# A change to a kernel

A Trainium2 kernel in raw Bass. Each change is traced through the code before it is run; then its result is given, and at the end why.

## The inputs

From the reference program:

~~~python
D_MODEL = 2048
BATCH = 1
SEQ = 256
DEPTH = 1
BRANCH_WIDTH = 1024
N_BRANCHES = 3
BLOCK_Q = 128
NORM_EPS = 1e-6
DA_HEADS = 8
DA_HEAD_DIM = 64
DA_V_DIM = 2 * DA_HEAD_DIM
ML_HEADS = 4
ML_QK_DIM = 128
ML_V_DIM = 256
ML_CONV = 4
ML_CHUNK = 64
ML_QK_WIDTH = 2 * ML_HEADS * ML_QK_DIM
DSA_HEADS = 8
DSA_LATENT = 256
DSA_V_DIM = 128
IDX_HEADS = 16
IDX_DIM = 64
IDX_TOPK_MAX = 256
IN_SPLITS = (
    DA_HEADS * 2 * DA_HEAD_DIM,
    DA_HEADS * 2 * DA_HEAD_DIM,
    DA_HEADS * DA_V_DIM,
    BRANCH_WIDTH,
    ML_QK_WIDTH,
    ML_HEADS * ML_V_DIM,
    2 * ML_HEADS,
    BRANCH_WIDTH,
    BRANCH_WIDTH,
    DSA_HEADS * DSA_LATENT,
    DSA_LATENT,
    IDX_HEADS * IDX_DIM,
    IDX_DIM,
    IDX_HEADS,
    BRANCH_WIDTH,
    N_BRANCHES * D_MODEL,
)
N_IN = sum(IN_SPLITS)
kernel_name = "hybrid_diffattn_mlstm_dsa_gated"
_drawn_inputs = setup_inputs
def setup_inputs(seed: int = 0) -> dict:
    key = jax.random.key(seed)
    ks = jax.random.split(key, 16)
    nrm = jax.random.normal
    f32 = jnp.float32
    x = nrm(ks[0], (BATCH, SEQ, D_MODEL), f32)
    pre_norm_g = 1.0 + 0.02 * nrm(ks[1], (DEPTH, D_MODEL), f32)
    w_in = nrm(ks[2], (DEPTH, D_MODEL, N_IN), f32) * (D_MODEL ** -0.5)
    da_lambda = 0.1 * nrm(ks[3], (DEPTH, 4, DA_HEAD_DIM), f32)
    da_norm_g = 1.0 + 0.02 * nrm(ks[4], (DEPTH, DA_V_DIM), f32)
    ml_conv_w = nrm(ks[5], (DEPTH, ML_CONV, ML_QK_WIDTH), f32) * (ML_CONV ** -0.5)
    ml_conv_b = 0.02 * nrm(ks[6], (DEPTH, ML_QK_WIDTH), f32)
    base = jnp.stack([jnp.zeros((ML_HEADS,), f32), jnp.linspace(3.0, 6.0, ML_HEADS, dtype=f32)])
    ml_gate_b = base[None] + 0.1 * nrm(ks[7], (DEPTH, 2, ML_HEADS), f32)
    ml_norm_g = 1.0 + 0.02 * nrm(ks[8], (DEPTH, ML_V_DIM), f32)
    dsa_kv_norm_g = 1.0 + 0.02 * nrm(ks[9], (DEPTH, DSA_LATENT), f32)
    dsa_ik_norm_g = 1.0 + 0.02 * nrm(ks[10], (DEPTH, IDX_DIM), f32)
    dsa_w_uv = nrm(ks[11], (DEPTH, DSA_HEADS, DSA_LATENT, DSA_V_DIM), f32) * (DSA_LATENT ** -0.5)
    w_branch = nrm(ks[12], (DEPTH, N_BRANCHES, BRANCH_WIDTH, D_MODEL), f32) * (BRANCH_WIDTH ** -0.5)
    w_out = nrm(ks[13], (DEPTH, D_MODEL, D_MODEL), f32) * (D_MODEL ** -0.5)
    post_norm_g = 1.0 + 0.02 * nrm(ks[14], (DEPTH, D_MODEL), f32)
    return {"x": x, "pre_norm_g": pre_norm_g, "w_in": w_in, "da_lambda": da_lambda,
            "da_norm_g": da_norm_g, "ml_conv_w": ml_conv_w, "ml_conv_b": ml_conv_b,
            "ml_gate_b": ml_gate_b, "ml_norm_g": ml_norm_g, "dsa_kv_norm_g": dsa_kv_norm_g,
            "dsa_ik_norm_g": dsa_ik_norm_g, "dsa_w_uv": dsa_w_uv, "w_branch": w_branch,
            "w_out": w_out, "post_norm_g": post_norm_g}
def setup_inputs(seed=0):
    import zlib
    import numpy as np
    out = dict(_drawn_inputs(seed))
    spreads = {}
    factors = {'da_lambda': 8.0,
     'da_norm_g': 4.81,
     'ml_conv_b': 8.0,
     'ml_norm_g': 7.666,
     'dsa_kv_norm_g': 8.0,
     'dsa_ik_norm_g': 3.815,
     'post_norm_g': 3.942}
    for name, (base, spread) in spreads.items():
        noise = np.random.default_rng([zlib.crc32(name.encode()), seed]).standard_normal(out[name].shape)
        drawn = base * np.exp(spread * noise) if base else spread * noise
        out[name] = __import__('jax').numpy.asarray(drawn.astype(out[name].dtype))
    for name, factor in factors.items():
        out[name] = (out[name] * factor).astype(out[name].dtype)
    return out
~~~

## The kernel

This version passes the check below. Parts that the changes do not touch are left out, as marked.

~~~python
import math
from contextlib import ExitStack
import concourse.bass as bass
from concourse import mybir
F32 = mybir.dt.float32
F32R = mybir.dt.float32r
ALU = mybir.AluOpType
ACT = mybir.ActivationFunctionType
AX = mybir.AxisListType
P = 128
D_MODEL = 2048
SEQ = 256
TILES = SEQ // P
KT = D_MODEL // P
WIDTH = 1024
YT = WIDTH // P
BRANCHES = 3
EPS = 1e-6
LAM_INIT = 0.8 - 0.6 * math.exp(0.0)
DA_HEADS, DA_DIM, DA_V = 8, 64, 128
ML_HEADS, ML_QK, ML_V, ML_CONV = 4, 128, 256, 4
DSA_HEADS, DSA_LATENT, DSA_V = 8, 256, 128
IDX_HEADS, IDX_DIM, TOPK = 16, 64, SEQ // 4
COL_A = 0
COL_ML_QKV = 4096
COL_ML_IF = 6144
COL_ML_OZ = 6152
COL_DSA_Q = 8200
COL_DSA_KV = 10248
COL_IQ = 10504
COL_IK = 11528
COL_DSA_Z = 11608
COL_GATES = 12632
KV0, IK0, IW0, IF0, SMALL = 0, 256, 320, 336, 344
X_LOADS = 8
X_COLS = D_MODEL // X_LOADS
GROUP = 512
UNIT_KT = 2
RING = 4
AHEAD = 4
FULL_UNITS = KT // UNIT_KT
HALF_UNITS = YT // UNIT_KT
IDX_TURNS = 2
IQ_TURN = 2
LATE = SEQ - TOPK
MASKED = -1e38
TAKEN = -3e38
class Part:
    def __init__(self, unit0, group0, turns, units, groups):
        self.unit0, self.group0, self.turns, self.units, self.groups = unit0, group0, turns, units, groups
    def unit(self, i, k):
        return i * self.units + (self.unit0 + k)
    def group(self, i, k):
        return i * self.groups + (self.group0 + k)
    def next(self, turns, units, groups):
        return Part(self.unit0 + self.turns * self.units, self.group0 + self.turns * self.groups,
                    turns, units, groups)
PA0 = Part(0, 0, 1, 2 * FULL_UNITS, 2)
FIRST = [(g, u) for u in range(2) for g in range(2)] + [(g, u) for g in range(2) for u in range(2, FULL_UNITS)]
PS = PA0.next(1, FULL_UNITS, 1)
PA1 = PS.next(1, 2 * FULL_UNITS, 2)
PA = PA1.next(2, 2 * FULL_UNITS, 2)
PB = PA.next(4, 2 * FULL_UNITS, 2)
PC = PB.next(4, 2 * FULL_UNITS, 2)
PAIR_UNITS = FULL_UNITS + HALF_UNITS
PP = [PC.next(4, PAIR_UNITS, 2)]
PV = PP[0].next(1, 2, 2)
PP.append(PV.next(4, PAIR_UNITS, 2))
PP.append(PP[1].next(4, PAIR_UNITS, 2))
PO = PP[2].next(1, 4 * FULL_UNITS, 4)
ALL_UNITS = PO.unit0 + PO.units
LAST_KEPT = RING
def landed_count(part, i, k):
    use = (part.unit0 + k) // RING
    small0, small1 = PS.unit0 // RING, PA1.unit0 // RING
    small_uses = min(max(use + 1 - small0, 0), small1 - small0)
    return i * (16 * part.units // RING) + (16 * (use + 1) + 32 * small_uses)
def unit_width(part, k):
    return SMALL if PS.unit0 <= part.unit0 + k < PA1.unit0 else GROUP
class Steps:
    def __init__(self, engine, sem):
        self.engine, self.sem, self.base, self.k, self.per, self.i = engine, sem, 0, 0, 0, 0
    def enter(self, i, per):
        self.base, self.i, self.per, self.k = self.base + self.k, i, per, 0
    def leave(self, turns):
        assert self.k == self.per, (self.k, self.per)
        self.base, self.k, self.per, self.i = self.base + turns * self.per, 0, 0, 0
    def step(self, instruction):
        self.k += 1
        instruction.then_inc(self.sem, 1)
        self.engine.wait_ge(self.sem, self.i * self.per + (self.base + self.k))
def build(nc, x, pre_norm_g, w_in, da_lambda, da_norm_g, ml_conv_w, ml_conv_b, ml_gate_b, ml_norm_g,
          dsa_kv_norm_g, dsa_ik_norm_g, dsa_w_uv, w_branch, w_out, post_norm_g, out):
    with ExitStack() as ctx:
        def sb(name, shape, dt=F32):
            return ctx.enter_context(nc.sbuf_tensor(name, shape, dt))
        def sem(name):
            return ctx.enter_context(nc.semaphore(name))
# ... lines 99 to 103 left out
        area0 = sb("area0", [P, TILES, 4096])
        area1 = sb("area1", [P, TILES, 4096])
        yhi = sb("yhi", [P, YT, SEQ], F32R)
        ylo = sb("ylo", [P, YT, SEQ], F32R)
# ... lines 108 to 112 left out
        ident = sb("ident", [P, P])
# ... lines 114 to 148 left out
        def view(base, at, *shape):
            n = 1
            for s in shape:
                n *= s
            flat = base[:, at:at + n]
            if len(shape) == 2:
                return flat.rearrange("p (a b) -> p a b", a=shape[0])
            if len(shape) == 3:
                return flat.rearrange("p (a b c) -> p a b c", a=shape[0], b=shape[1])
            return flat
        early = mixed[:, :, :].rearrange("p t n -> p (t n)")
        x_sb = mixed
# ... lines 161 to 202 left out
        dsa_s = view(scratch, 1152, 3 * P)
        dsa_sig = view(scratch, 1536, TILES, P)
        yb_T = [view(room0, 0, 4, SEQ), view(scratch, 768, 4, SEQ)]
        yc_T = [view(area0[:, c, :], 2048, 4, SEQ) for c in range(2)]
        MERGED_AT = {7: (0,), 8: (1,), 9: (2, 3), 10: (4,), 11: (5,)}
        merged_T = [view(area0[:, c // 2, :], 1024 * (c % 2), 4, SEQ) for c in range(3)]
        out_sb = area0[:, :, 0:D_MODEL]
        x_again = area0[:, :, D_MODEL:2 * D_MODEL]
        post_g = area1[:, 0, D_MODEL:2 * D_MODEL]
        stream = [[ctx.enter_context(nc.psum_tensor(f"stream{g}{t}", [P, GROUP], F32)) for t in range(TILES)]
                  for g in range(2)]
        M = [ctx.enter_context(nc.psum_tensor(f"mixer{n}", [P, GROUP], F32)) for n in range(4)]
        x_banks = [M[1], M[2], M[0], M[1], M[3], M[2], M[0], M[1]]
        def x_bank(k):
            return M[3] if k == 1 else x_banks[k // 2]
        def out_pair(g):
            return (PP[2].group0 + g) % 2
        iq_group0 = PC.group0 + 2 * IQ_TURN
        iq_banks = [stream[(iq_group0 + j // 2) % 2][j % 2] for j in range(4)]
        x_landed = [None] + [sem(f"x_landed{n}") for n in range(1, X_LOADS)]
        x_first = [sem(f"x_first{j}") for j in range(UNIT_KT)]
        rows_landed, g_landed = sem("rows_landed"), sem("g_landed")
        consts_landed = sem("consts_landed")
        half_landed = [sem(f"half_landed{n}") for n in range(2)]
# ... lines 227 to 229 left out
        end_landed = sem("end_landed")
# ... lines 231 to 233 left out
        units_done = sem("units_done")
# ... lines 235 to 240 left out
        xhi_ready, xlo_ready = sem("xhi_ready"), sem("xlo_ready")
# ... lines 242 to 261 left out
        y_turned, yhi_ready, ylo_ready = sem("y_turned"), sem("yhi_ready"), sem("ylo_ready")
# ... lines 263 to 270 left out
        dsa_out, dsa_y, dsa_tz = sem("dsa_out"), sem("dsa_y"), sem("dsa_tz")
        merged_turned, merged_psum, y_psum = sem("merged_turned"), sem("merged_psum"), sem("y_psum")
# ... lines 273 to 276 left out
        ROW_OUT = D_MODEL // GROUP
        x_d = x[0].rearrange("(t p) d -> p t d", p=P)
# ... lines 279 to 284 left out
        def _(sp):
            def load_group(units, part, i, k0, source, col, ahead=False, waited=False):
                for u in range(units):
                    k = k0 + u
                    slot = (part.unit0 + k) % RING
                    if not (waited and u == 0):
                        sp.wait_ge(wlo_ready, part.unit(i, k) - RING + 1 + (ahead and u == units - 1))
                    sp.dma_start(raw[:, slot, :, :],
                                 source[:, UNIT_KT * u:UNIT_KT * (u + 1), bass.ds(col, GROUP)]
                                 ).then_inc(raw_landed[slot], 16)
            def load_small(u):
                slot = (PS.unit0 + u) % RING
                sp.wait_ge(wlo_ready, PS.unit(0, u) - RING + 1)
                for at, col, n in ((KV0, COL_DSA_KV, DSA_LATENT), (IK0, COL_IK, IDX_DIM + IDX_HEADS),
                                   (IF0, COL_ML_IF, 2 * ML_HEADS)):
                    sp.dma_start(raw[:, slot, :, at:at + n],
                                 w_in_d[:, UNIT_KT * u:UNIT_KT * (u + 1), col:col + n]
                                 ).then_inc(raw_landed[slot], 16)
            def load_x(n):
                part_of_x = slice(n * X_COLS, (n + 1) * X_COLS)
                sp.dma_start(x_sb[:, :, part_of_x], x_d[:, :, part_of_x]).then_inc(x_landed[n], 16)
            def load_first(k, halves=(slice(None),)):
                g, u = FIRST[k]
                if k >= RING:
                    sp.wait_ge(wlo_ready, k - RING + 1)
                for j in halves:
                    sp.dma_start(raw[:, k % RING, j, :],
                                 w_in_d[:, UNIT_KT * u:UNIT_KT * (u + 1),
                                        COL_A + g * GROUP:COL_A + (g + 1) * GROUP][:, j, :]
                                 ).then_inc(half_landed[k] if j == 0 else raw_landed[k % RING], 16)
            for j in range(UNIT_KT):
                sp.dma_start(x_sb[:, :, j * P:(j + 1) * P], x_d[:, :, j * P:(j + 1) * P]).then_inc(x_first[j], 16)
                load_first(0, (j,))
            load_first(1, (0, 1))
            load_x(1)
            load_first(2)
            load_first(3)
            for k in range(4, 2 * FULL_UNITS):
                if k < X_LOADS + 2:
                    load_x(k - 2)
                load_first(k)
            sp.dma_start(rows[0:32, :], ml_conv_w[0].rearrange("j (b d) -> (j b) d", d=P)).then_inc(rows_landed, 16)
            sp.dma_start(rows[32:40, :], ml_conv_b[0].rearrange("(b d) -> b d", d=P)).then_inc(rows_landed, 16)
            for to, of in ((lam_in[:, :, :].rearrange("p a b -> p (a b)"), da_lambda[0].rearrange("a b -> (a b)")),
                           (da_g[:, :], da_norm_g[0]), (ml_g[:, :], ml_norm_g[0]), (kv_g[:, :], dsa_kv_norm_g[0]),
                           (ik_g[:, :], dsa_ik_norm_g[0]), (gate_b[:, :], ml_gate_b[0].rearrange("a b -> (a b)"))):
                sp.dma_start(to, of.partition_broadcast(P)).then_inc(consts_landed, 16)
            for u in range(FULL_UNITS):
                load_small(u)
# ... lines 334 to 349 left out
            for b in range(BRANCHES):
                if b == 1:
                    for g in range(2):
                        slot = (PV.unit0 + g) % RING
                        sp.wait_ge(wlo_ready, PV.unit0 + g - RING + 1)
                        for c in range(2):
                            if c == 1:
                                sp.wait_ge(uv_landed, 16 * (g + 1))
                            sp.dma_start(raw[:, slot, c, :].rearrange("p (h v) -> p h v", v=P),
                                         dsa_w_uv[0, 4 * g:4 * g + 4, c * P:(c + 1) * P].rearrange("h p v -> p h v")
# ... lines 360 to 364 left out
                    load_group(HALF_UNITS, PP[b], i, FULL_UNITS, w_branch_d[b], i * GROUP, waited=True)
            for i in range(PP[2].turns):
                load_group(FULL_UNITS, PP[2], i, 0, w_in_d, i * GROUP + (COL_GATES + 2 * D_MODEL), ahead=True)
                if i == 0:
                    sp.wait_ge(ylo_ready, 13)
                if i < TILES:
                    sp.dma_start(x_again[:, i, :], x_d[:, i, :]).then_inc(end_landed, 16)
                if i == TILES:
                    sp.dma_start(post_g, post_norm_g[0].partition_broadcast(P)).then_inc(end_landed, 16)
                load_group(HALF_UNITS, PP[2], i, FULL_UNITS, w_branch_d[2], i * GROUP, waited=True)
            for g in range(ROW_OUT):
                load_group(FULL_UNITS, PO, 0, g * FULL_UNITS, w_out_d, g * GROUP)
            for t in range(TILES):
                for g in range(ROW_OUT):
                    columns = slice(g * GROUP, (g + 1) * GROUP)
                    sp.wait_ge(y_dve, t * ROW_OUT + g + 1)
                    sp.dma_start(out_d[:, t, columns], out_sb[:, t, columns]).then_inc(stored, 16)
            sp.wait_ge(stored, 16 * TILES * ROW_OUT)
        @block.gpsimd
        def _(pool):
# ... lines 385 to 404 left out
            def fetch_da(at, n):
                nc.gpsimd.tensor_copy((da_q, da_k, da_v)[n], area0[:, :, bass.ds(at + n * WIDTH, P)]
                                      ).then_inc(da_v_fetched if n == 2 else da_fetched, 1)
            def put_da(at):
                nc.gpsimd.tensor_tensor(da_sq, da_o, da_o, ALU.mult).then_inc(da_pool, 1)
                nc.gpsimd.tensor_copy(area0[:, :, bass.ds(at, P)], da_o).then_inc(da_pool, 1)
# ... lines 411 to 452 left out
            def fetch_iw(at):
                nc.gpsimd.tensor_copy(iw_pair, small[:, :, bass.ds(at, 2)]).then_inc(iw_fetched, 1)
# ... lines 455 to 466 left out
        def _(act):
            def round_unit(part, i, k):
                n = k + AHEAD
                slot = (part.unit0 + n) % RING
                width = unit_width(part, n)
                act.wait_ge(raw_landed[slot], landed_count(part, i, n))
                if part.unit0 + n >= RING:
                    act.wait_ge(units_done, part.unit(i, n) - RING + 1)
                nc.scalar.activation(whi[:, slot, :, 0:width], raw[:, slot, :, 0:width], ACT.Copy
                                     ).then_inc(whi_ready, 1)
            def take_group(part, i, k_end, bank_pair, to, width=GROUP):
                act.wait_ge(units_done, part.unit(i, k_end))
                for t in range(TILES):
                    nc.scalar.activation(to[t], stream[bank_pair][t][:, 0:width], ACT.Copy, scale=rstdx[:, t:t + 1]
                                         ).then_inc(banks_free, 1)
            nc.scalar.dma_start(rows_g[:, :], pre_norm_g[0].rearrange("(b d) -> b d", d=P)).then_inc(g_landed, 16)
            act.wait_ge(cols_turned, 1)
            nc.scalar.activation(cols[:, 40:56], M[0][:, 0:KT], ACT.Copy).then_inc(cols_ready, 1)
            act.wait_ge(cols_ready, 1)
            def x_high(k):
                nc.scalar.activation(xhi[:, k, :], x_bank(k)[:, (k % 2) * SEQ:(k % 2 + 1) * SEQ], ACT.Copy,
                                     scale=cols[:, 40 + k:41 + k]).then_inc(xhi_ready, 1)
            def round_half(u, j):
                act.wait_ge(raw_landed[u] if j else half_landed[u], 16)
                nc.scalar.activation(whi[:, u, j, :], raw[:, u, j, :], ACT.Copy
                                     ).then_inc(whi_ready if j else half_whi, 1)
# ... lines 493 to 496 left out
            for j in range(2):
                round_half(1, j)
            for b in range(1, 8):
                round_unit(PA0, 0, b + 1 - AHEAD)
                act.wait_ge(x_turned, b + 2)
                for k in range(2 * b, 2 * b + 2):
                    x_high(k)
            def square_x(t):
                nc.scalar.activation(area1[:, t, 0:D_MODEL], x_sb[:, t, :], ACT.Square,
                                     accum_out=ssx[:, t:t + 1]).then_inc(ssx_ready, 1)
            def take_da(part, i, g, of_turn):
                take_group(part, i, (g + 1) * FULL_UNITS, (part.group0 + g) % 2,
                           [area0[:, t, bass.ds(i * 2 * GROUP + (of_turn * 2 + g) * GROUP, GROUP)]
                            for t in range(TILES)])
            for u in range(9 - AHEAD, 10):
                round_unit(PA0, 0, u)
                if u in (6, 7):
                    square_x(u - 6)
# ... lines 515 to 618 left out
            def gates(part, i, n0):
                act.wait_ge(units_done, part.unit(i, FULL_UNITS))
                act.wait_ge(prod_ready, i * 2 + (2 * n0 + 2))
                for t in range(TILES):
                    nc.scalar.activation(sig[:, t, :], stream[part.group0 % 2][t][:, :], ACT.Tanh,
                                         scale=half_rstdx[:, t:t + 1]).then_inc(gate_tanh, 1)
            with act.Fori(0, IDX_TURNS) as i:
                for v in range(PAIR_UNITS):
# ... lines 627 to 636 left out
                    if v == FULL_UNITS - 1:
                        gates(PP[0], i, 0)
            nc.scalar.activation(chi[:, :, :], cT, ACT.Copy).then_inc(chi_ready, 1)
            with act.Fori(IDX_TURNS, PP[0].turns) as i:
                for v in range(PAIR_UNITS):
                    round_unit(PP[0], i, v)
                    if v == FULL_UNITS - 1:
                        gates(PP[0], i, 0)
            def round_y(n, turned, blocks=range(4)):
                for b in blocks:
                    act.wait_ge(y_turned, 4 * n + b + 1)
                    nc.scalar.activation(yhi[:, 2 * b:2 * b + 2, :], turned[b // 2][:, 2 * (b % 2):2 * (b % 2) + 2, :],
                                         ACT.Copy).then_inc(yhi_ready, 1)
            act.wait_ge(units_done, PV.unit0)
            round_y(0, yb_T)
            for g in range(2):
                round_unit(PV, 0, g)
                act.wait_ge(units_done, PV.unit0 + g + 1)
                for t in range(TILES):
                    nc.scalar.activation(dsa_v[:, t, g * GROUP:(g + 1) * GROUP], stream[(PV.group0 + g) % 2][t][:, :],
                                         ACT.Copy).then_inc(v_taken, 1)
            with act.Fori(0, PP[1].turns) as i:
                for v in range(PAIR_UNITS):
# ... lines 660 to 662 left out
                    if u == 2:
                        act.wait_ge(dsa_negmax, h * 2 + 2)
                        for t, a, n in ((0, 0, P), (1, P, 2 * P)):
                            nc.scalar.activation(dsa_s[:, a:a + n], dsa_s[:, a:a + n], ACT.Exp,
                                                 bias=dsa_negmax_c[:, t:t + 1], accum_out=dsa_sum_c[:, t:t + 1]
                                                 ).then_inc(dsa_exp, 1)
                        act.wait_ge(dsa_y, h * 2 + 1)
                        nc.scalar.activation(dsa_sig, area0[:, :, bass.ds(h * P + 3 * WIDTH, P)], ACT.Tanh,
                                             scale=0.5).then_inc(dsa_tz, 1)
                    if u == 3:
                        act.wait_ge(dsa_pT_psum, h + 1)
                        nc.scalar.activation(dsa_pT, M[2][:, 0:3 * P], ACT.Copy).then_inc(dsa_pT_ready, 1)
                    if v == FULL_UNITS - 1:
                        gates(PP[1], i, 4)
            act.wait_ge(units_done, PP[2].unit0)
            round_y(1, yc_T, range(3))
            def merged_high(b):
                if b < 6:
                    act.wait_ge(merged_turned, b // 2 + 1)
                    turned = merged_T[b // 2][:, 2 * (b % 2):2 * (b % 2) + 2, :]
                else:
                    act.wait_ge(merged_psum, b - 5)
                    turned = M[b % 4][:, :].rearrange("p (k s) -> p k s", k=2)
                nc.scalar.activation(xhi[:, 2 * b:2 * b + 2, :], turned, ACT.Copy).then_inc(merged_hi, 1)
            for i in range(PP[2].turns - 1):
                for v in range(PAIR_UNITS):
                    round_unit(PP[2], i, v)
                    if i == 0 and v == 0:
                        act.wait_ge(y_psum, 1)
                        nc.scalar.activation(yhi[:, 6:8, :], M[3][:, :].rearrange("p (k s) -> p k s", k=2),
                                             ACT.Copy).then_inc(yhi_ready, 1)
                    if v == FULL_UNITS - 1:
                        gates(PP[2], i, 8)
            for v in range(PAIR_UNITS):
# ... lines 697 to 699 left out
                if v >= FULL_UNITS - 1:
                    act.wait_ge(units_done, PP[2].unit(PP[2].turns - 1, FULL_UNITS))
                    for b in MERGED_AT[v]:
                        merged_high(b)
# ... lines 704 to 725 left out
        def _(dve):
            steps = Steps(dve, dve_step)
            def turn_block(to, of, n):
                p, c = n // 4, n % 4
                return nc.vector.transpose(to[c * 32:(c + 1) * 32, :, :, p * 32:(p + 1) * 32],
                                           of[p * 32:(p + 1) * 32, :, :, c * 32:(c + 1) * 32])
            def split_unit(part, i, k):
                n = k + AHEAD
                slot = (part.unit0 + n) % RING
                width = unit_width(part, n)
                dve.wait_ge(whi_ready, part.unit(i, n) + 1)
                nc.vector.tensor_tensor(wlo[:, slot, :, 0:width], raw[:, slot, :, 0:width],
                                        whi[:, slot, :, 0:width].bitcast(F32), ALU.subtract).then_inc(wlo_ready, 1)
# ... lines 739 to 748 left out
            def x_low(k):
                dve.wait_ge(xhi_ready, k + 1)
                nc.vector.scalar_tensor_tensor(xlo[:, k, :], x_bank(k)[:, (k % 2) * SEQ:(k % 2 + 1) * SEQ],
                                               cols[:, 40 + k:41 + k], xhi[:, k, :].bitcast(F32),
                                               ALU.mult, ALU.subtract).then_inc(xlo_ready, 1)
            def split_half(u, j):
                dve.wait_ge(whi_ready if j else half_whi, u + 1)
                nc.vector.tensor_tensor(wlo[:, u, j, :], raw[:, u, j, :], whi[:, u, j, :].bitcast(F32),
                                        ALU.subtract).then_inc(wlo_ready if j else half_wlo, 1)
            for j in range(2):
                x_low(j)
                split_half(0, j)
            for j in range(2):
                split_half(1, j)
            for b in range(1, 8):
                split_unit(PA0, 0, b + 1 - AHEAD)
                dve.wait_ge(xhi_ready, 2 * b + 2)
                for k in range(2 * b, 2 * b + 2):
                    x_low(k)
            for u in range(9 - AHEAD, 9):
                split_unit(PA0, 0, u)
            dve.wait_ge(ssx_ready, 2)
            nc.vector.tensor_scalar(rstdx, ssx, 1.0 / D_MODEL, EPS, ALU.mult, ALU.add).then_inc(msx_ready, 1)
            dve.wait_ge(stdx_ready, 1)
            nc.vector.reciprocal(rstdx, rstdx).then_inc(rstdx_ready, 1)
            dve.wait_ge(rstdx_ready, 1)
            nc.vector.tensor_scalar(half_rstdx, rstdx, 0.5, None, ALU.mult).then_inc(rstdx_ready, 1)
            for u in range(9, 2 * FULL_UNITS):
                split_unit(PA0, 0, u)
# ... lines 778 to 827 left out
            def turn_qk(h, blocks):
                dve.wait_ge(da_fetched, 2 * h + 2)
                for n in blocks:
                    last = turn_block(da_qkT.rearrange("p n (t s) -> p n t s", t=TILES), da_qk, n)
                if n == 15:
                    last.then_inc(da_turned, 1)
# ... lines 834 to 902 left out
            def take_iq(g):
                for j in range(4):
                    if j < 3:
                        dve.wait_ge(iq_block, 3 * g + j + 1)
                    else:
                        dve.wait_ge(units_done, PC.unit(IQ_TURN, (g + 1) * FULL_UNITS))
                    nc.vector.tensor_reduce(iqT[g][:, j, TOPK:], iq_banks[j][:, 0:2 * LATE].rearrange("p (a s) -> p s a", a=2),
                                            AX.X, ALU.add).then_inc(iq_taken, 1)
                nc.vector.memset(spare[0], 0.0).then_inc(banks_free, TILES)
# ... lines 912 to 995 left out
            def gate_branch(part, i, n0):
                dve.wait_ge(units_done, part.unit(i, PAIR_UNITS))
                dve.wait_ge(gate_tanh, i * 2 + (2 * n0 + 4))
                for t in range(TILES):
                    columns = mixed[:, t, bass.ds(i * GROUP, GROUP)]
                    nc.vector.scalar_tensor_tensor(prod[:, t, :] if n0 else columns, sig[:, t, :], 1.0,
                                                   stream[(part.group0 + 1) % 2][t][:, :], ALU.add, ALU.mult
                                                   ).then_inc(prod_ready, 1)
                if n0:
                    for t in range(TILES):
                        dve.wait_ge(prod_ready, i * 2 + (2 * n0 + t + 3))
                        columns = mixed[:, t, bass.ds(i * GROUP, GROUP)]
                        nc.vector.tensor_tensor(columns, columns, prod[:, t, :], ALU.add).then_inc(mixed_added, 1)
            def turn_yb(n):
                c = n // 16
                last = turn_block(yb_T[c].rearrange("p k (t s) -> p k t s", t=TILES),
                                  area1[:, :, 3 * WIDTH + c * 512:3 * WIDTH + (c + 1) * 512].rearrange(
                                      "p t (k d) -> p k t d", d=P), n % 16)
                if n % 16 == 15:
                    last.then_inc(y_turned, 2)
# ... lines 1016 to 1038 left out
            def turn_q(h, blocks):
                dve.wait_ge(dsa_fetched, h + 1)
                for n in blocks:
                    last = turn_block(dsa_qT.rearrange("p k (t s) -> p k t s", t=TILES),
                                      dsa_q.rearrange("p t (k d) -> p k t d", d=P), n)
                if n == 15:
                    last.then_inc(dsa_turned, 1)
            def carry_wait():
                nc.vector.tensor_copy(wait_carrier, causal[:, 0:1])
# ... lines 1048 to 1070 left out
                    gate_branch(PP[0], i, 0)
                steps.leave(1)
            dve.wait_ge(prod_ready, 2 + 2 * PP[0].turns)
            def split_y(n, turned, blocks=range(4)):
                for b in blocks:
                    of = (turned[b // 2][:, 2 * (b % 2):2 * (b % 2) + 2, :] if turned else
                          M[3][:, :].rearrange("p (k s) -> p k s", k=2))
                    dve.wait_ge(yhi_ready, 4 + 4 * n + b + 1)
                    nc.vector.tensor_tensor(ylo[:, 2 * b:2 * b + 2, :], of,
                                            yhi[:, 2 * b:2 * b + 2, :].bitcast(F32), ALU.subtract
                                            ).then_inc(ylo_ready, 1)
            split_y(0, yb_T)
            for g in range(2):
                split_unit(PV, 0, g)
            dve.wait_ge(ylo_ready, 9)
            steps.step(nc.vector.tensor_scalar(select, idx_acc, 0.5 * (MASKED + TAKEN), MASKED, ALU.is_gt, ALU.mult))
            steps.step(nc.vector.tensor_tensor(select, select, causal[:, :], ALU.min))
            steps.step(nc.vector.tensor_copy(select[0:TOPK, 0:P], causal[0:TOPK, 0:P]))
            def turn_yc(i, n):
                if n == 0:
                    dve.wait_ge(dsa_y, 4 * i + 5)
                columns = slice(3 * WIDTH + i * 256, 3 * WIDTH + (i + 1) * 256)
                last = turn_block(yc_T[i // 2][:, 2 * (i % 2):2 * (i % 2) + 2, :].rearrange(
                                      "p k (t s) -> p k t s", t=TILES),
                                  area0[:, :, columns].rearrange("p t (k d) -> p k t d", d=P), n)
                if n == 15:
                    last.then_inc(y_turned, 1)
            for i in range(PP[1].turns):
                steps.enter(0, 2 * 4)
                for v in range(PAIR_UNITS):
                    split_unit(PP[1], i, v)
                    s, u = v // 6, v % 6
                    h = i * 2 + s
                    if i > 0 and v < 8:
                        for n in range(2):
                            turn_yc(i - 1, 2 * v + n)
                    if u in (3, 5) and h < DSA_HEADS - 1:
                        turn_q(h + 1, range(8) if u == 3 else range(8, 16))
                    if u == 1:
# ... lines 1110 to 1123 left out
                    if u == 4:
                        dve.wait_ge(dsa_out, h + 1)
                        for t in range(TILES):
                            nc.vector.scalar_tensor_tensor(area0[:, t, bass.ds(h * P + 3 * WIDTH, P)],
                                                           M[3][:, t * P:(t + 1) * P], dsa_rsum_c[:, t:t + 1],
                                                           dsa_sig[:, t, :], ALU.mult, ALU.mult).then_inc(dsa_y, 1)
                gate_branch(PP[1], i, 4)
                steps.leave(1)
            split_y(1, yc_T, range(3))
            def turn_mixed(c, n):
                if n == 0:
                    dve.wait_ge(mixed_added, 2 * (PP[1].turns + c + 1))
                last = turn_block(merged_T[c].rearrange("p k (t s) -> p k t s", t=TILES),
                                  mixed[:, :, c * GROUP:(c + 1) * GROUP].rearrange("p t (k d) -> p k t d", d=P), n)
                if n == 15:
                    last.then_inc(merged_turned, 1)
            dve.wait_ge(mixed_added, 2 * PP[1].turns)
            for i in range(PP[2].turns - 1):
                for v in range(PAIR_UNITS):
                    split_unit(PP[2], i, v)
                    if i == 0 and v == 1:
                        split_y(1, None, (3,))
                    if i > 0 and v < 8:
                        for n in range(2):
                            turn_mixed(i - 1, 2 * v + n)
                gate_branch(PP[2], i, 8)
            def merged_low(b):
                dve.wait_ge(merged_hi, b + 1)
                turned = (merged_T[b // 2][:, 2 * (b % 2):2 * (b % 2) + 2, :] if b < 6
                          else M[b % 4][:, :].rearrange("p (k s) -> p k s", k=2))
                nc.vector.tensor_tensor(xlo[:, 2 * b:2 * b + 2, :], turned,
                                        xhi[:, 2 * b:2 * b + 2, :].bitcast(F32), ALU.subtract).then_inc(merged_lo, 1)
            for v in range(PAIR_UNITS):
                split_unit(PP[2], PP[2].turns - 1, v)
# ... lines 1158 to 1164 left out
            def take_out(g, t):
                columns = slice(g * GROUP, (g + 1) * GROUP)
                dve.wait_ge(out_ss, TILES * g + t + 1)
                nc.vector.tensor_tensor(out_sb[:, t, columns], stream[out_pair(g)][t][:, :], post_g[:, columns],
                                        ALU.mult).then_inc(out_taken, 1)
# ... lines 1170 to 1197 left out
        def _(pe):
# ... lines 1199 to 1215 left out
            def multiply_early(k, j):
                high, low = whi[:, k, j, :], wlo[:, k, j, :]
                pe.wait_ge(xhi_ready, j + 1)
                pe.wait_ge(whi_ready if j else half_whi, k + 1)
                for t in range(TILES):
                    nc.tensor.matmul(stream[k][t][:, :], xhi[:, j, t * P:(t + 1) * P], high, start=j == 0, stop=False)
                pe.wait_ge(xlo_ready, j + 1)
                for t in range(TILES):
                    nc.tensor.matmul(stream[k][t][:, :], xlo[:, j, t * P:(t + 1) * P], high, start=False, stop=False)
                pe.wait_ge(wlo_ready if j else half_wlo, k + 1)
                for t in range(TILES):
                    last = nc.tensor.matmul(stream[k][t][:, :], xhi[:, j, t * P:(t + 1) * P], low,
                                            start=False, stop=False)
                if j == UNIT_KT - 1:
                    last.then_inc(units_done, 1)
            def open_banks(part, i, k):
                pe.wait_ge(banks_free, i * (2 * part.groups) + (2 * (part.group0 + k) + 2))
            pe.wait_ge(masks_ready, 1)
            def keep_busy(n):
                for _ in range(n):
                    nc.tensor.transpose(stream[0][1][:, 0:P], ident[:, :], ident[:, :])
            keep_busy(4)
            pe.wait_ge(g_landed, 16)
            nc.tensor.transpose(M[0][:, 0:KT], rows_g[:, :], ident[0:KT, 0:KT]).then_inc(cols_turned, 1)
            keep_busy(3)
            def turn_x(b, halves=range(UNIT_KT)):
                if b == 2:
                    pe.wait_ge(cols_ready, 1)
                if b >= 3:
                    pe.wait_ge(xlo_ready, b - 2 if b < 5 else 2 * (b - 4) + 2)
                for j in halves:
                    pe.wait_ge(x_landed[b] if b else x_first[j], 16)
                    for t in range(TILES):
                        kt = 2 * b + j
                        last = nc.tensor.transpose(x_bank(kt)[:, j * SEQ + t * P:j * SEQ + (t + 1) * P],
                                                   x_sb[:, t, kt * P:(kt + 1) * P], ident[:, :])
                    if b == 0 or j == 1:
                        last.then_inc(x_turned, 1)
            turn_x(0, (0,))
            keep_busy(4)
            turn_x(0, (1,))
            keep_busy(1)
            multiply_early(0, 0)
            multiply_early(0, 1)
            multiply_early(1, 0)
            turn_x(1)
            multiply_early(1, 1)
            for k in range(2, 2 * FULL_UNITS):
                g, u = FIRST[k]
                if k <= X_LOADS + 1:
                    pe.wait_ge(xlo_ready, UNIT_KT * u + 2)
                multiply(PA0, 0, k, u, FULL_UNITS, g, xhi, xlo)
                if k < X_LOADS:
# ... lines 1269 to 1364 left out
            def project_iq_pair(v):
                for blocks in ((0, 1), (2, 3)):
                    for n in (v, v + 1):
                        project_iq(n, blocks)
# ... lines 1369 to 1416 left out
            def gate_units(part, i, v, n0):
                if v == 0:
                    pe.wait_ge(gate_tanh, i * 2 + (2 * n0 + 2))
                multiply(part, i, v, v, FULL_UNITS, part.group0 % 2, xhi, xlo)
            def branch_units(part, i, v, n0, ylo_count):
                if v == FULL_UNITS:
                    pe.wait_ge(prod_ready, i * 2 + (2 * n0 + 2))
                    pe.wait_ge(banks_free, 4 + 2 * PP[0].group0)
                    pe.wait_ge(ylo_ready, ylo_count)
                multiply(part, i, v, v - FULL_UNITS, HALF_UNITS, (part.group0 + 1) % 2, yhi, ylo)
# ... lines 1427 to 1491 left out
            def turn_merged(b):
                for j in range(2):
                    for t in range(TILES):
                        kt = 2 * b + j
                        last = nc.tensor.transpose(M[b % 4][:, j * SEQ + t * P:j * SEQ + (t + 1) * P],
                                                   mixed[:, t, kt * P:(kt + 1) * P], ident[:, :])
                last.then_inc(merged_psum, 1)
            def pair_turn(i, first):
                for v in range(PAIR_UNITS):
                    if v < FULL_UNITS:
                        gate_units(PP[2], i, v, 8)
                    else:
                        branch_units(PP[2], i, v, 8, 13)
                    if first and v == 0:
                        pe.wait_ge(dsa_y, 1 + TILES * DSA_HEADS)
                        for j in range(2):
                            for t in range(TILES):
                                kt = 6 + j
                                last = nc.tensor.transpose(M[3][:, j * SEQ + t * P:j * SEQ + (t + 1) * P],
                                                           area0[:, t, 3 * WIDTH + kt * P:3 * WIDTH + (kt + 1) * P],
                                                           ident[:, :])
                        last.then_inc(y_psum, 1)
            pair_turn(0, True)
            with pe.Fori(1, PP[2].turns - 1) as i:
                pair_turn(i, False)
# ... lines 1517 to 1542 left out
_INS = ["x", "pre_norm_g", "w_in", "da_lambda", "da_norm_g", "ml_conv_w", "ml_conv_b", "ml_gate_b", "ml_norm_g",
        "dsa_kv_norm_g", "dsa_ik_norm_g", "dsa_w_uv", "w_branch", "w_out", "post_norm_g"]
def kernel(**inputs):
# ... lines 1546 to 1550 left out
    for name in _INS:
        a = np.ascontiguousarray(inputs[name])
        arrays[f"in_{name}"] = a
        args.append(nc.dram_tensor(f"in_{name}", a.shape, mybir.dt.from_np(a.dtype), kind="ExternalInput").ap())
    out = nc.dram_tensor("out_0", (1, SEQ, D_MODEL), F32, kind="ExternalOutput").ap()
# ... lines 1556 to 1559 left out
~~~

## The check

Each version is built for the chip and then run in the instruction-level simulator with its race detector on. The run must end, and the outputs must be finite and agree with the reference within bounds. A version can fail by a data race, a semaphore race, a deadlock, NaN or inf, wrong values, a read of memory that it has not written, or a refusal by the build. The simulator fills memory that was never written with NaN and refuses most reads of bytes that still belong to an earlier tile. The race detector takes semaphore waits and drains, with what follows from them, as order. Queue order serves between TensorE's matmuls and transposes, except in the row-tile case below; on another engine it does not order a compute instruction's write after an earlier compute instruction's read, whatever the distance. It also counts as data races, when nothing orders them, two engines on one PSUM bank and 32-partition quadrant, reads included; two matmuls from different row tiles of one tiling mode into one bank and quadrant; and two Pool instructions in which different Q7 cores both read or both write the same 16 partitions, the cores being counted from each operand's start partition. A wait on an engine's compute instruction covers its earlier compute instructions. Most reads of SBUF or PSUM bytes last written under another tensor's name are refused, padding included.

## Change 1, to the kernel above

~~~diff
--- before.py
+++ after.py
@@ -203,7 +203,7 @@
         dsa_s = view(scratch, 1152, 3 * P)
         dsa_sig = view(scratch, 1536, TILES, P)
         yb_T = [view(room0, 0, 4, SEQ), view(scratch, 768, 4, SEQ)]
-        yc_T = [view(area0[:, c, :], 2048, 4, SEQ) for c in range(2)]
+        yc_T = view(area0[:, 0, :], 2048, 4, SEQ)
         MERGED_AT = {7: (0,), 8: (1,), 9: (2, 3), 10: (4,), 11: (5,)}
         merged_T = [view(area0[:, c // 2, :], 1024 * (c % 2), 4, SEQ) for c in range(3)]
         out_sb = area0[:, :, 0:D_MODEL]
@@ -219,8 +219,7 @@
             return (PP[2].group0 + g) % 2
         iq_group0 = PC.group0 + 2 * IQ_TURN
         iq_banks = [stream[(iq_group0 + j // 2) % 2][j % 2] for j in range(4)]
-        x_landed = [None] + [sem(f"x_landed{n}") for n in range(1, X_LOADS)]
-        x_first = [sem(f"x_first{j}") for j in range(UNIT_KT)]
+        x_landed = [sem(f"x_landed{n}") for n in range(X_LOADS)]
         rows_landed, g_landed = sem("rows_landed"), sem("g_landed")
         consts_landed = sem("consts_landed")
         half_landed = [sem(f"half_landed{n}") for n in range(2)]
@@ -312,9 +311,8 @@
                                  w_in_d[:, UNIT_KT * u:UNIT_KT * (u + 1),
                                         COL_A + g * GROUP:COL_A + (g + 1) * GROUP][:, j, :]
                                  ).then_inc(half_landed[k] if j == 0 else raw_landed[k % RING], 16)
-            for j in range(UNIT_KT):
-                sp.dma_start(x_sb[:, :, j * P:(j + 1) * P], x_d[:, :, j * P:(j + 1) * P]).then_inc(x_first[j], 16)
-                load_first(0, (j,))
+            load_x(0)
+            load_first(0, (0, 1))
             load_first(1, (0, 1))
             load_x(1)
             load_first(2)
@@ -365,13 +363,12 @@
                     load_group(HALF_UNITS, PP[b], i, FULL_UNITS, w_branch_d[b], i * GROUP, waited=True)
             for i in range(PP[2].turns):
                 load_group(FULL_UNITS, PP[2], i, 0, w_in_d, i * GROUP + (COL_GATES + 2 * D_MODEL), ahead=True)
-                if i == 0:
-                    sp.wait_ge(ylo_ready, 13)
-                if i < TILES:
-                    sp.dma_start(x_again[:, i, :], x_d[:, i, :]).then_inc(end_landed, 16)
                 if i == TILES:
                     sp.dma_start(post_g, post_norm_g[0].partition_broadcast(P)).then_inc(end_landed, 16)
                 load_group(HALF_UNITS, PP[2], i, FULL_UNITS, w_branch_d[2], i * GROUP, waited=True)
+                if i < TILES:
+                    sp.wait_ge(ylo_ready, 13)
+                    sp.dma_start(x_again[:, i, :], x_d[:, i, :]).then_inc(end_landed, 16)
             for g in range(ROW_OUT):
                 load_group(FULL_UNITS, PO, 0, g * FULL_UNITS, w_out_d, g * GROUP)
             for t in range(TILES):
@@ -497,10 +494,12 @@
             for j in range(2):
                 round_half(1, j)
             for b in range(1, 8):
-                round_unit(PA0, 0, b + 1 - AHEAD)
                 act.wait_ge(x_turned, b + 2)
                 for k in range(2 * b, 2 * b + 2):
                     x_high(k)
+                if b == 1:
+                    round_unit(PA0, 0, 2 - AHEAD)
+                round_unit(PA0, 0, b + 2 - AHEAD)
             def square_x(t):
                 nc.scalar.activation(area1[:, t, 0:D_MODEL], x_sb[:, t, :], ACT.Square,
                                      accum_out=ssx[:, t:t + 1]).then_inc(ssx_ready, 1)
@@ -508,7 +507,7 @@
                 take_group(part, i, (g + 1) * FULL_UNITS, (part.group0 + g) % 2,
                            [area0[:, t, bass.ds(i * 2 * GROUP + (of_turn * 2 + g) * GROUP, GROUP)]
                             for t in range(TILES)])
-            for u in range(9 - AHEAD, 10):
+            for u in range(10 - AHEAD, 10):
                 round_unit(PA0, 0, u)
                 if u in (6, 7):
                     square_x(u - 6)
@@ -642,13 +641,11 @@
                     round_unit(PP[0], i, v)
                     if v == FULL_UNITS - 1:
                         gates(PP[0], i, 0)
-            def round_y(n, turned, blocks=range(4)):
-                for b in blocks:
-                    act.wait_ge(y_turned, 4 * n + b + 1)
-                    nc.scalar.activation(yhi[:, 2 * b:2 * b + 2, :], turned[b // 2][:, 2 * (b % 2):2 * (b % 2) + 2, :],
-                                         ACT.Copy).then_inc(yhi_ready, 1)
-            act.wait_ge(units_done, PV.unit0)
-            round_y(0, yb_T)
+            def round_y(b, turned):
+                nc.scalar.activation(yhi[:, 2 * b:2 * b + 2, :], turned, ACT.Copy).then_inc(yhi_ready, 1)
+            for b in range(4):
+                act.wait_ge(y_turned, b + 1)
+                round_y(b, yb_T[b // 2][:, 2 * (b % 2):2 * (b % 2) + 2, :])
             for g in range(2):
                 round_unit(PV, 0, g)
                 act.wait_ge(units_done, PV.unit0 + g + 1)
@@ -674,8 +671,6 @@
                         nc.scalar.activation(dsa_pT, M[2][:, 0:3 * P], ACT.Copy).then_inc(dsa_pT_ready, 1)
                     if v == FULL_UNITS - 1:
                         gates(PP[1], i, 4)
-            act.wait_ge(units_done, PP[2].unit0)
-            round_y(1, yc_T, range(3))
             def merged_high(b):
                 if b < 6:
                     act.wait_ge(merged_turned, b // 2 + 1)
@@ -688,9 +683,13 @@
                 for v in range(PAIR_UNITS):
                     round_unit(PP[2], i, v)
                     if i == 0 and v == 0:
-                        act.wait_ge(y_psum, 1)
-                        nc.scalar.activation(yhi[:, 6:8, :], M[3][:, :].rearrange("p (k s) -> p k s", k=2),
-                                             ACT.Copy).then_inc(yhi_ready, 1)
+                        for b in range(2, 4):
+                            act.wait_ge(y_psum, b - 1)
+                            round_y(b, M[b][:, :].rearrange("p (k s) -> p k s", k=2))
+                    if i == 0 and v == 4:
+                        for b in range(2):
+                            act.wait_ge(y_turned, 4 + b + 1)
+                            round_y(b, yc_T[:, 2 * b:2 * b + 2, :])
                     if v == FULL_UNITS - 1:
                         gates(PP[2], i, 8)
             for v in range(PAIR_UNITS):
@@ -761,11 +760,13 @@
             for j in range(2):
                 split_half(1, j)
             for b in range(1, 8):
-                split_unit(PA0, 0, b + 1 - AHEAD)
                 dve.wait_ge(xhi_ready, 2 * b + 2)
                 for k in range(2 * b, 2 * b + 2):
                     x_low(k)
-            for u in range(9 - AHEAD, 9):
+                if b == 1:
+                    split_unit(PA0, 0, 2 - AHEAD)
+                split_unit(PA0, 0, b + 2 - AHEAD)
+            for u in range(10 - AHEAD, 9):
                 split_unit(PA0, 0, u)
             dve.wait_ge(ssx_ready, 2)
             nc.vector.tensor_scalar(rstdx, ssx, 1.0 / D_MODEL, EPS, ALU.mult, ALU.add).then_inc(msx_ready, 1)
@@ -1071,39 +1072,31 @@
                     gate_branch(PP[0], i, 0)
                 steps.leave(1)
             dve.wait_ge(prod_ready, 2 + 2 * PP[0].turns)
-            def split_y(n, turned, blocks=range(4)):
-                for b in blocks:
-                    of = (turned[b // 2][:, 2 * (b % 2):2 * (b % 2) + 2, :] if turned else
-                          M[3][:, :].rearrange("p (k s) -> p k s", k=2))
-                    dve.wait_ge(yhi_ready, 4 + 4 * n + b + 1)
-                    nc.vector.tensor_tensor(ylo[:, 2 * b:2 * b + 2, :], of,
-                                            yhi[:, 2 * b:2 * b + 2, :].bitcast(F32), ALU.subtract
-                                            ).then_inc(ylo_ready, 1)
-            split_y(0, yb_T)
+            def split_y(b, turned, rounded):
+                dve.wait_ge(yhi_ready, rounded)
+                nc.vector.tensor_tensor(ylo[:, 2 * b:2 * b + 2, :], turned, yhi[:, 2 * b:2 * b + 2, :].bitcast(F32),
+                                        ALU.subtract).then_inc(ylo_ready, 1)
+            for b in range(4):
+                split_y(b, yb_T[b // 2][:, 2 * (b % 2):2 * (b % 2) + 2, :], 4 + b + 1)
             for g in range(2):
                 split_unit(PV, 0, g)
             dve.wait_ge(ylo_ready, 9)
             steps.step(nc.vector.tensor_scalar(select, idx_acc, 0.5 * (MASKED + TAKEN), MASKED, ALU.is_gt, ALU.mult))
             steps.step(nc.vector.tensor_tensor(select, select, causal[:, :], ALU.min))
             steps.step(nc.vector.tensor_copy(select[0:TOPK, 0:P], causal[0:TOPK, 0:P]))
-            def turn_yc(i, n):
+            def turn_yc(n):
                 if n == 0:
-                    dve.wait_ge(dsa_y, 4 * i + 5)
-                columns = slice(3 * WIDTH + i * 256, 3 * WIDTH + (i + 1) * 256)
-                last = turn_block(yc_T[i // 2][:, 2 * (i % 2):2 * (i % 2) + 2, :].rearrange(
-                                      "p k (t s) -> p k t s", t=TILES),
-                                  area0[:, :, columns].rearrange("p t (k d) -> p k t d", d=P), n)
+                    dve.wait_ge(dsa_y, 1 + TILES * DSA_HEADS // 2)
+                last = turn_block(yc_T.rearrange("p k (t s) -> p k t s", t=TILES),
+                                  area0[:, :, 3 * WIDTH:3 * WIDTH + 512].rearrange("p t (k d) -> p k t d", d=P), n)
                 if n == 15:
-                    last.then_inc(y_turned, 1)
+                    last.then_inc(y_turned, 2)
             for i in range(PP[1].turns):
                 steps.enter(0, 2 * 4)
                 for v in range(PAIR_UNITS):
                     split_unit(PP[1], i, v)
                     s, u = v // 6, v % 6
                     h = i * 2 + s
-                    if i > 0 and v < 8:
-                        for n in range(2):
-                            turn_yc(i - 1, 2 * v + n)
                     if u in (3, 5) and h < DSA_HEADS - 1:
                         turn_q(h + 1, range(8) if u == 3 else range(8, 16))
                     if u == 1:
@@ -1129,7 +1122,6 @@
                                                            dsa_sig[:, t, :], ALU.mult, ALU.mult).then_inc(dsa_y, 1)
                 gate_branch(PP[1], i, 4)
                 steps.leave(1)
-            split_y(1, yc_T, range(3))
             def turn_mixed(c, n):
                 if n == 0:
                     dve.wait_ge(mixed_added, 2 * (PP[1].turns + c + 1))
@@ -1141,8 +1133,15 @@
             for i in range(PP[2].turns - 1):
                 for v in range(PAIR_UNITS):
                     split_unit(PP[2], i, v)
+                    if i == 0 and v < 4:
+                        for n in range(4):
+                            turn_yc(4 * v + n)
                     if i == 0 and v == 1:
-                        split_y(1, None, (3,))
+                        for b in range(2, 4):
+                            split_y(b, M[b][:, :].rearrange("p (k s) -> p k s", k=2), 8 + b - 1)
+                    if i == 0 and v == 5:
+                        for b in range(2):
+                            split_y(b, yc_T[:, 2 * b:2 * b + 2, :], 10 + b + 1)
                     if i > 0 and v < 8:
                         for n in range(2):
                             turn_mixed(i - 1, 2 * v + n)
@@ -1244,21 +1243,19 @@
                 if b >= 3:
                     pe.wait_ge(xlo_ready, b - 2 if b < 5 else 2 * (b - 4) + 2)
                 for j in halves:
-                    pe.wait_ge(x_landed[b] if b else x_first[j], 16)
+                    pe.wait_ge(x_landed[b], 16)
                     for t in range(TILES):
                         kt = 2 * b + j
                         last = nc.tensor.transpose(x_bank(kt)[:, j * SEQ + t * P:j * SEQ + (t + 1) * P],
                                                    x_sb[:, t, kt * P:(kt + 1) * P], ident[:, :])
                     if b == 0 or j == 1:
                         last.then_inc(x_turned, 1)
-            turn_x(0, (0,))
+            turn_x(0)
             keep_busy(4)
-            turn_x(0, (1,))
-            keep_busy(1)
             multiply_early(0, 0)
             multiply_early(0, 1)
+            turn_x(1)
             multiply_early(1, 0)
-            turn_x(1)
             multiply_early(1, 1)
             for k in range(2, 2 * FULL_UNITS):
                 g, u = FIRST[k]
@@ -1504,13 +1501,14 @@
                         branch_units(PP[2], i, v, 8, 13)
                     if first and v == 0:
                         pe.wait_ge(dsa_y, 1 + TILES * DSA_HEADS)
-                        for j in range(2):
-                            for t in range(TILES):
-                                kt = 6 + j
-                                last = nc.tensor.transpose(M[3][:, j * SEQ + t * P:j * SEQ + (t + 1) * P],
-                                                           area0[:, t, 3 * WIDTH + kt * P:3 * WIDTH + (kt + 1) * P],
-                                                           ident[:, :])
-                        last.then_inc(y_psum, 1)
+                        for b in range(2, 4):
+                            for j in range(2):
+                                for t in range(TILES):
+                                    kt = 2 * b + j
+                                    last = nc.tensor.transpose(M[b][:, j * SEQ + t * P:j * SEQ + (t + 1) * P],
+                                                               area0[:, t, 3 * WIDTH + kt * P:3 * WIDTH + (kt + 1) * P],
+                                                               ident[:, :])
+                            last.then_inc(y_psum, 1)
             pair_turn(0, True)
             with pe.Fori(1, PP[2].turns - 1) as i:
                 pair_turn(i, False)
~~~

### Trace

1. The diff, hunk by hunk.
 - `yc_T`: one view of area0 tile 0, columns 2048..3071, 4 blocks of 256.
 - Semaphores: `x_first` goes and `x_landed[0]` appears.
 - SP start: `load_x(0)`, then `load_first(0, (0, 1))`.
 - SP turn PP[2]: the `x_again` load and `wait_ge(ylo_ready, 13)` move behind the half group, and now apply at i=0 and i=1.
 - ACT start: `x_high` before `round_unit`; indices b+2-AHEAD, an extra one at b=1; the tail loop starts at 6.
 - ACT `round_y(b, turned)`: `wait_ge(units_done, PV.unit0)` goes, as does `wait_ge(units_done, PP[2].unit0)`.
 - ACT PP[2] i=0: v=0 rounds M[2] and M[3]; v=4 rounds `yc_T`.
 - DVE start: the same shift as ACT. DVE `split_y`: new arguments. `turn_yc`: moves from PP[1] to PP[2] i=0, v<4. Splits at v=1 and v=5.
 - PE start: `turn_x(0)` whole, `turn_x(1)` earlier. PE pair turn: transposes into M[2] and M[3], `y_psum` to 2.

2. Start, SP and x. X_COLS is 256, so `load_x(0)` brings kt 0 and 1. Both halves of `turn_x(0)` wait `x_landed[0]` for 16, one DMA's full count. `x_turned` still rises at each half of b=0 and once at b=1: 1, 2, 3. `load_first(0, (0, 1))` increments `half_landed[0]` and `raw_landed[0]` once each, as the two single calls did.

3. Can the new start order deadlock? FIRST gives k=2 (0,1), k=3 (1,1), k=4..9 group 0 with u=2..7. ACT b=1 waits `x_turned` 3. PE reaches `turn_x(1)` after `multiply_early(0, 1)`, which needs only the `x_high`, `x_low`, half rounds and splits that stand ahead on ACT and DVE. Then ACT rounds n=2 and n=3, below RING, so with no `units_done` wait. `load_first(2)` and `load_first(3)` carry no SP wait. DVE b=1 waits `xhi_ready` 4, makes xlo 4, and splits n=2 and n=3. PE k=2 needs `xlo_ready` 4: met.
 The line that calls the later `turn_x` is left out (after `if k < X_LOADS:`); it is unchanged.

4. Later trips, taking that call as one block b=k per unit. ACT b=2 rounds n=4 after `units_done` 1; b=4 rounds n=6 after 3; b=7 rounds n=9 after 6. By block b PE has finished unit k=b, so `units_done` is b+1, above b-1. PE k=4 needs xlo 6 and the split of n=4, both from DVE b=2. PE k=9 needs xlo 16 and n=9, from DVE b=7. SP `load_first(9)` waits `wlo_ready` 6, the split of unit 5 in DVE b=3. The tail starts at u=6, n=10, with no gap or repeat; `square_x` keeps u=6 and 7. No cycle.

5. Banks at the start. `x_bank(0)` is M[1], `x_bank(1)` M[3], block 1 M[2]. M[2] is fresh for block 1, so the earlier `turn_x(1)` meets no reader. DVE keeps `dve.wait_ge(xhi_ready, 2 * b + 2)` before both reads of the block's bank, so ACT has left it. Block 3 reuses M[1] after xlo 1, block 4 reuses M[3] after xlo 2, block 5 reuses M[2] after xlo 4. `keep_busy` and `multiply_early` share stream[0][1] on PE's own queue, busy writes first, then `start=j == 0`.

6. The removed `units_done` wait before branch b's rounding: may ACT overwrite yhi while PE still reads it for PP[0]? `turn_yb` can raise `y_turned` early, so that gives no order. ACT's preceding instruction path is `round_unit(PP[0], 3, 11)`: n=15, and it waits for `part.unit(3, 15) - RING + 1` = unit0+36+15-3 = unit0+48. PP[0] has 4 × 12 = 48 units, so this is PV.unit0, the very value deleted. The second deletion matches: the last `round_unit` of PP[1] waits PP[2].unit0, and v=0 of PP[2] waits one more. DVE's ylo writes follow through `yhi_ready`.

7. Counts. Branch b leaves `yhi_ready` at 8, and the kept `wait_ge(ylo_ready, 9)` puts ylo at 9. In PP[2], ACT rounds b=2, 3 (9, 10), then b=0, 1 (11, 12). DVE waits 8+b-1 = 9, 10 and 10+b+1 = 11, 12. ylo ends at 13 with b=1. `y_turned` goes 4 to 6 by `then_inc(y_turned, 2)`; ACT waits 5 and 6. `y_psum` waits are b-1 = 1, 2.

8. Does the SP wait on ylo 13 block its own producers? ylo 13 comes at DVE v=5, whose `split_unit` handles n=9, a half-group unit. The half group is now loaded before the wait; its last unit 11 waits for the split of unit 7, DVE v=3. ACT v=4 waits `y_turned`, finished at DVE v=3, which needs only ACT v=3. DVE v=1 waits yhi 10 from ACT v=0, which waits PE's transposes after unit 0; those wait `dsa_y` 17, complete in PP[1]. PE needs ylo 13 only at v=8. DVE v=8 needs the next turn's unit 0, loaded after SP passes. It progresses.

9. Is `x_again[:, 0]`, columns 2048..4095, safe over `yc_T` and the y columns? ylo 13 follows DVE's last read of `yc_T`; it waited on yhi 12, after ACT's reads; ACT waited `y_turned` 6, after DVE's transposes of area0, and `y_psum` 2, after PE's reads of both tiles. So both loads are ordered. merged_T and out_sb lie below column 2048. The `end_landed` order is still x, x, post_g; its waits are left out.

10. PE writing M[2]: is an older reader open? ACT's `dsa_pT` copy reads M[2]. Its printed consumer chain is pT, PE's product, `dsa_out`, then `dsa_y`, with the PE product lines left out. Independently, ACT's final PP[1] `round_unit` v=11 comes after that copy, and its whi feeds PP[2] unit 3, not unit 0, so that route is too late; however `gate_units` at PP[2] v=0 waits `gate_tanh`. That is at v=7, before head 7's copy at v=9, so it does not close it either. The M[3] value read for `dsa_y` 17 uses head 7's transposed probabilities, so the `dsa_pT_ready` dependence through `dsa_out` is what closes it. DVE's older reads precede `dsa_y` 17 on its own engine. ACT and DVE then take M[2] in turn by yhi 9 and M[3] by yhi 10; PE fills M[3] while ACT may read M[2], a different bank. Later `turn_merged(6)` into M[2] follows PE's ylo 13 wait.

11. `turn_yc` data: it waits 1+8 = 9, heads 0..3, exactly columns 3072..3583; blocks 0..3 land in yhi 0:4. PE takes kt 4..7 after `dsa_y` 17. The 4×2×32 transposes have the shape of `turn_yb`. The iq turn is taken from PSUM into `iqT`; by PP[2] columns 2048..3071 of tile 0 likely hold nothing live. The M reads of ACT and DVE are fp32, one PSUM tensor input each, legal.

12. Waits that left with the old `turn_yc`: `dsa_y` 4i+5, at even heads 2, 4, 6 only. Head 1 in turn 0 rewrites the same statistics with no such wait before it, in the same unrolled code (part left out, 1110 to 1123), so the head order rests on other waits. `Steps` keeps 8 per turn.

13. Forecast: a pass. The riskiest access is the new PE transpose into M[2], closed by `pe.wait_ge(dsa_y, 1 + TILES * DSA_HEADS)`; next is yhi without the deleted waits, closed by `act.wait_ge(units_done, part.unit(i, n) - RING + 1)`. Doubt stays with the left-out lines.

Verdict before the run: it passes the check (chance of passing: 88 in 100).

### Result

The version passed the check. It also gave the right result on a Trainium2 chip.

## Why change 1 passed

A near version failed with a data race:

~~~text
PsumBankConflict: PSUM bank conflict (core 0): DVE READ(mixer2) and the earlier Activation READ(mixer2) both use PSUM bank 6, partitions 0-31, and nothing orders them: the earlier instruction is Activation instruction #10 and engine DVE is only synchronized with Activation instructions through #9.
Prior Instruction I-1398 : ACT Activation out=[dt.float32r@xboth_set+1536:[[8192, 128], [1, 256]]] in=[dt.float32@mixer2_set+256:[[512, 128], [1, 256]], 0, dt.float32@cols_set+43:[[56, 128], [1, 1]], 0] func=ActivationFunctionType.Copy  update:S[xhi_ready]++1
[cut]
~~~

From that version to this one:

~~~diff
--- before.py
+++ after.py
@@ -761,4 +761,5 @@
                 split_half(1, j)
             for b in range(1, 8):
+                dve.wait_ge(xhi_ready, 2 * b + 2)
                 for k in range(2 * b, 2 * b + 2):
                     x_low(k)
~~~

At the start, one PSUM bank serves two readers. For b=1, `x_bank(2)` and `x_bank(3)` are both M[2], in different column halves. ACT reads the bank in `x_high(2)` and `x_high(3)`, and DVE reads it in `x_low(2)` and `x_low(3)`. The checker and the Trainium skill's PSUM page both count two engines on one bank and 32-partition quadrant as a conflict, reads and disjoint columns included.

The line that keeps the pair apart is `dve.wait_ge(xhi_ready, 2 * b + 2)`, which stands before both `x_low` calls. At b=1 it waits for 4, so `x_high(3)` is complete before DVE touches M[2]. The wait inside `x_low(2)` asks only for `k + 1` = 3.

The near version lacked exactly that line. Its message names ACT's read of mixer2 with `cols_set+43`, which is k=3, as Activation instruction #10, while DVE was synchronized only through #9. The DVE reader is therefore likely `x_low(2)`. Change 1 moves `split_unit` from before this wait to after the `x_low` pair, and moves ACT's `round_unit` behind the `x_high` pair, but keeps the full wait. Block 0 needs no such line, since k=0 and k=1 use M[1] and M[3]. The same line protects the bank in the passing kernel before the change. The chip run of this version gave the right result; the near version on a chip is not run.

The trace in hindsight. The forecast was right. Step 5 decided the place that the near run shows: "DVE keeps `dve.wait_ge(xhi_ready, 2 * b + 2)` before both reads of the block's bank, so ACT has left it". Step 13 ranked M[2] in PP[2] and the yhi overwrite higher, though the near fault was at the start. Steps 3 and 4 assumed the left-out `turn_x` call. Step 10 rested on the left-out PE product lines and the left-out `turn_merged` call, and step 12 on left-out DVE lines. The clean run settles, for the checker, the doubts about M[2] in PP[2], about the waits that left with the old `turn_yc`, and about a deadlock at the SP wait for `ylo_ready` 13.

To carry over. When rounding and splitting work is moved around reads of a PSUM bank that ACT and DVE share, check that DVE's first read waits for ACT's last read of the whole bank, not just for the half it consumes; disjoint columns of one bank still conflict.
